# A change to a kernel

A Trainium2 kernel in Tile for eight cores. Each change is traced through the code before it is run; then its result is given, and at the end why.

## The inputs

From the reference program:

~~~python
D_MODEL = 1024
BATCH = 1
SEQ = 256
DEPTH = 2
N_HEADS = 16
HEAD_DIM = D_MODEL // N_HEADS
N_KV_GROUPS = 4
HEADS_PER_GROUP = N_HEADS // N_KV_GROUPS
N_BRANCH = 3
CMP_LEN = 32
CMP_STRIDE = 16
CMP_HIDDEN = 4 * HEAD_DIM
SLC_LEN = 64
SLC_TOP_N = 16
WINDOW = 512
Q_BLOCK = 64
D_FF = 2816
CONV_WIDTH = 3
RMS_EPS = 1e-6
NEG_INF = -1e30
FORCE_SCORE = 1e30
kernel_name = "yoco_shortconv_nsa_macaron_trunk"
_drawn_inputs = setup_float32
def setup_float32(seed: int = 0) -> dict:
    key = jax.random.key(0)
    ks = jax.random.split(key, 20)
    f32 = jnp.float32
    D = D_MODEL
    n_a = DEPTH // 2
    n_b = DEPTH - n_a
    kv_cols = N_BRANCH * 2 * N_KV_GROUPS * HEAD_DIM
    def dense(k, shape, fan_in):
        return jax.random.normal(k, shape, f32) * fan_in ** -0.5
    def small(k, shape, s):
        return jax.random.normal(k, shape, f32) * s
    return {
        "x": jax.random.normal(ks[0], (BATCH, SEQ, D), f32),
        "c": jax.random.normal(ks[1], (BATCH, D), f32),
        "ada_w": dense(ks[2], (DEPTH, D, 9 * D), D),
        "ada_b": small(ks[3], (DEPTH, 9 * D), 0.01),
        "norm_g": 1.0 + small(ks[4], (DEPTH, 3, 2, D), 0.05),
        "ffn_w_in": dense(ks[5], (DEPTH, 2, D, 2 * D_FF), D),
        "ffn_w_out": dense(ks[6], (DEPTH, 2, D_FF, D), D_FF),
        "a_w_in": dense(ks[7], (n_a, D, 3 * D), D),
        "a_conv": dense(ks[8], (n_a, CONV_WIDTH, D), CONV_WIDTH),
        "a_w_out": dense(ks[9], (n_a, D, D), D),
        "kv_norm_g": 1.0 + small(ks[10], (D,), 0.05),
        "kv_ada_w": dense(ks[11], (D, 2 * D), D),
        "kv_ada_b": small(ks[12], (2 * D,), 0.01),
        "kv_w": dense(ks[13], (D, kv_cols), D),
        "cmp_pos": small(ks[14], (2, CMP_LEN, HEAD_DIM), 0.1),
        "cmp_w1": dense(ks[15], (2, CMP_LEN * HEAD_DIM, CMP_HIDDEN), CMP_LEN * HEAD_DIM),
        "cmp_w2": dense(ks[16], (2, CMP_HIDDEN, HEAD_DIM), CMP_HIDDEN),
        "b_w_in": dense(ks[17], (n_b, D, N_HEADS * HEAD_DIM + N_BRANCH * N_HEADS), D),
        "b_w_out": dense(ks[18], (n_b, N_HEADS * HEAD_DIM, D), N_HEADS * HEAD_DIM),
    }
def setup_float32(seed=0):
    import zlib
    import numpy as np
    out = dict(_drawn_inputs(seed))
    spreads = {}
    factors = {'ada_b': 2.838, 'kv_norm_g': 3.079, 'kv_ada_b': 8.0, 'cmp_pos': 9.158}
    for name, (base, spread) in spreads.items():
        noise = np.random.default_rng([zlib.crc32(name.encode()), seed]).standard_normal(out[name].shape)
        drawn = base * np.exp(spread * noise) if base else spread * noise
        out[name] = jnp.asarray(drawn.astype(out[name].dtype))
    for name, factor in factors.items():
        out[name] = (out[name] * factor).astype(out[name].dtype)
    return out
def setup_inputs():
    return {k: jnp.asarray(v).astype(jnp.bfloat16) for k, v in setup_float32(0).items()}
~~~

## The kernel

This version passes the check below.

~~~python
import math
import concourse.bass as bass
from concourse import mybir
BF = mybir.dt.bfloat16
F32 = mybir.dt.float32
ALU = mybir.AluOpType
ACT = mybir.ActivationFunctionType
AX = mybir.AxisListType
GROUPS = [list(range(8))]
W8 = ("core_a", "core_b", "hbm")
D = 1024
NEG = -1e30
EPS = 1e-6
def input_shard_spec():
    return {
        "ffn_w_out": (None, None, W8, None),
        "a_w_out": (None, W8, None),
        "b_w_out": (None, W8, None),
        "a_conv": (None, None, W8),
        "kv_ada_w": (None, W8),
        "cmp_w1": ("hbm", None, None),
        "cmp_w2": ("hbm", None, None),
        "cmp_pos": ("hbm", None, None),
    }
class K:
    def __init__(self, tc, ins, outs):
        self.tc, self.nc = tc, tc.nc
        full = lambda v: v[tuple(slice(None) for _ in v.shape)]
        self.ins = {k: full(v) for k, v in ins.items()}
        self.out = full(outs[0])
    def t(self, shape, dt, name, pool=None):
        return (pool or self.cp).tile(shape, dt, name=name)
    def ps(self, tag, shape, dt=F32):
        return self.pp[tag].tile(shape, dt, name="ps_" + tag)
    def load(self, out, in_):
        return self.nc.sync.dma_start(out=out, in_=in_)
    def exchange(self, dst, src, pace=0, **pat):
        cc = self.cc
        sem = self.sems.pop(0)
        inc = cc.remote_dma_broadcast_einops(dst, src, remote_sem=sem, **pat)
        if pace and self.queue:
            self.pump(pace, self.nc.gpsimd.nop())
        cc.wait_inc(sem, inc, acquire=[dst])
    def buffers(self):
        self.yr = [[self.t([128, 1024], BF, f"y_rcv{a}{i}") for i in range(2)] for a in range(2)]
        self.hr = [[self.t([128, 8, 8, 16], BF, f"h_rcv{a}{i}") for i in range(2)] for a in range(2)]
        self.kr = [self.t([128, 8, 8, 16], BF, f"k_rcv{a}") for a in range(2)]
        self.mr = {(l, s): self.t([128, 8, 3], F32, f"m_rcv{l}{s}") for l in range(2) for s in range(3)}
        self.mkr = self.t([128, 8, 2], F32, "mk_rcv")
        self.cr = self.t([128, 8, 16], BF, "c_rcv")
        every = self.yr[0] + self.yr[1] + self.hr[0] + self.hr[1] + self.kr + list(self.mr.values()) + [self.mkr, self.cr]
        full = lambda v: v[tuple(slice(None) for _ in v.shape)]
        return [full(v) for v in every]
    def sigmoid(self, out, z, scale=1.0):
        nc = self.nc
        nc.vector.tensor_scalar_max(out, z, -40.0 / scale)
        nc.scalar.activation(out, out, ACT.Exp, scale=-scale)
        nc.scalar.activation(out, out, ACT.Ln, bias=1.0)
        return nc.scalar.activation(out, out, ACT.Exp, scale=-1.0)
    def rsqrt(self, y, ss):
        self.nc.scalar.activation(y, ss, ACT.Ln, scale=1.0 / D, bias=self.eps[:])
        self.nc.scalar.activation(y, y, ACT.Exp, scale=-0.5)
    def load_vecs(self):
        nc, ins = self.nc, self.ins
        v1 = self.t([128, 128], BF, "v1")
        v2 = self.t([128, 128], BF, "v2")
        v3 = self.t([128, 128], BF, "v3")
        rows = lambda ap, n: ap.rearrange(n + " (c q) -> (" + n + " c) q", q=128)
        v0 = self.t([8, 128], BF, "v0")
        self.load(v0[:], rows(ins["c"], "b"))
        self.v = (v0, v1, v2, v3)
    def load_vecs2(self):
        ins = self.ins
        v0, v1, v2, v3 = self.v
        rows = lambda ap, n: ap.rearrange(n + " (c q) -> (" + n + " c) q", q=128)
        self.load(v1[0:96, :], ins["norm_g"].rearrange("l s j (c q) -> (l s j c) q", q=128))
        self.load(v2[0:72, :], rows(ins["ada_b"][0:1], "b"))
    def load_late_vecs(self):
        ins, v3 = self.ins, self.v[3]
        rows = lambda ap, n: ap.rearrange(n + " (c q) -> (" + n + " c) q", q=128)
        for out, in_ in (
            (v3[0:72, :], rows(ins["ada_b"][1:2], "b")),
            (v3[72:80, :], ins["kv_norm_g"].rearrange("(c q) -> c q", q=128)),
            (v3[80:96, :], ins["kv_ada_b"].rearrange("(c q) -> c q", q=128)),
            (v3[96:99, :], ins["a_conv"][0]),
            (v3[99:115, :], ins["cmp_pos"].rearrange("k (j l) d -> (k j) (l d)", l=2)),
        ):
            self.load(out, in_)
    def consts(self):
        nc = self.nc
        ident = self.t([128, 128], BF, "ident")
        nc.gpsimd.memset(ident[:], 0.0)
        nc.gpsimd.affine_select(out=ident[:], in_=ident[:], compare_op=ALU.not_equal, fill=1.0, base=0, pattern=[[-1, 128]], channel_multiplier=1)
        self.ident = ident
        self.eps = self.t([128, 1], F32, "eps")
        nc.vector.memset(self.eps[:], EPS)
        self.ones = self.t([128, 128], BF, "ones")
        nc.vector.memset(self.ones[:], 1.0)
        selr = self.t([128, 16], F32, "selr")
        nc.vector.reduce_sum(selr[:], ident[:].rearrange("p (r j) -> p j r", j=16), axis=AX.X)
        self.identf = self.t([6, 6], F32, "identf")
        nc.vector.tensor_copy(self.identf[:], ident[0:6, 0:6])
        self.sel = self.t([128, 16], BF, "sel")
        nc.vector.tensor_copy(self.sel[:], selr[:])
    def late_consts(self):
        nc = self.nc
        mask = self.t([128, 128], BF, "mask")
        nc.gpsimd.memset(mask[:], 0.0)
        nc.gpsimd.affine_select(out=mask[:], in_=mask[:], compare_op=ALU.is_ge, fill=NEG, base=0, pattern=[[-1, 128]], channel_multiplier=1)
        self.mask = mask
        self.cmask = []
        for a in range(2):
            m = self.t([128, 16], BF, f"cmask{a}")
            nc.gpsimd.memset(m[:], 0.0)
            nc.gpsimd.affine_select(out=m[:], in_=m[:], compare_op=ALU.is_ge, fill=NEG, base=a * 128 - 31, pattern=[[-16, 16]], channel_multiplier=1)
            self.cmask.append(m)
        yield
        self.valid = self.t([128, 1], F32, "valid")
        nc.gpsimd.memset(self.valid[:], 1.0)
        nc.gpsimd.affine_select(out=self.valid[:], in_=self.valid[:], compare_op=ALU.is_ge, fill=0.0, base=-31, pattern=[[0, 1]], channel_multiplier=1)
        it = self.t([128, 544], F32, "iota")
        nc.gpsimd.iota(it[:, 0:256], pattern=[[1, 256]], base=0, channel_multiplier=0, allow_small_or_imprecise_dtypes=True)
        nc.gpsimd.iota(it[:, 256:512], pattern=[[1, 256]], base=0, channel_multiplier=0, allow_small_or_imprecise_dtypes=True)
        nc.gpsimd.iota(it[:, 512:528], pattern=[[16, 16]], base=31, channel_multiplier=0, allow_small_or_imprecise_dtypes=True)
        nc.gpsimd.iota(it[:, 528:544], pattern=[[1, 16]], base=1, channel_multiplier=0, allow_small_or_imprecise_dtypes=True)
        yield
        P = nc.gpsimd
        slope = self.t([128, 16], F32, "slope")
        nc.scalar.activation(slope[:], it[:, 528:544], ACT.Exp, scale=-0.5 * math.log(2.0))
        own = self.t([128, 2], F32, "slope_own")
        nc.vector.tensor_copy(own[:], slope[:, bass.ds(self.pid_v * 2, 2)])
        hi = self.t([128, 2], BF, "slope_hi")
        P.tensor_copy(hi[:], own[:])
        lo = self.t([128, 2], BF, "slope_lo")
        P.tensor_tensor(lo[:], own[:], hi[:], ALU.subtract)
        self.qa, self.ka = [], []
        for j in range(2):
            q = self.t([128, 256], BF, f"qa{j}")
            k = self.t([128, 528], BF, f"ka{j}")
            nc.gpsimd.memset(q[:], 0.0)
            nc.gpsimd.memset(k[:], 0.0)
            r = 64 if j == 0 else 0
            for off, s in ((0, hi), (32, lo)):
                P.tensor_copy(q[r + off:r + off + 1, :], s[r + off:r + off + 1, j:j + 1].to_broadcast([1, 256]))
                P.tensor_copy(k[r + off:r + off + 1, :], it[r + off:r + off + 1, 0:528])
            self.qa.append(q)
            self.ka.append(k)
            yield
    def q(self, us, out, in_):
        self.queue.append((us, out, in_, self.need))
    def pump(self, us, after=None):
        while self.queue and (us > 0 or self.queue[0][3] <= self.hb + 1):
            t, out, in_, _ = self.queue.pop(0)
            i = self.load(out, in_)
            if after is not None:
                self.tc.add_manual_dep(i.ins, after.ins.name, mybir.DependencyInfo(mybir.DependencyClass.Sync, mybir.DependencyReason.DATA), reason="load pacing")
            us -= t
    def load_ada(self, layer, sub):
        w = self.ap_.tile([128, 8, 384], BF, name="ada_w")
        src = self.ins["ada_w"][layer].rearrange("(k p) f -> p k f", p=128)
        for k in range(0, 8, 4):
            self.q(1.2, w[:, k:k + 4], src[:, k:k + 4, bass.ds(self.pid_s * 384 + sub * 3072, 384)])
        self.ada_w[layer, sub] = w
    def load_ffn(self, layer, i):
        nc, ins = self.nc, self.ins
        w = self.ap_.tile([128, 8, 2, 352], BF, name="win")
        src = ins["ffn_w_in"][layer, i].rearrange("(k p) f -> p k f", p=128)
        for g in range(2):
            for k in range(0, 8, 4):
                self.q(1.1, w[:, k:k + 4, g, :], src[:, k:k + 4, bass.ds(self.pid_s * 352 + g * 2816, 352)])
        wo = self.ap_.tile([128, 3, D], BF, name="wout")
        self.q(0.8, wo[:, 0, :], ins["ffn_w_out"][layer, i, 0:128])
        self.q(0.8, wo[:, 1, :], ins["ffn_w_out"][layer, i, 128:256])
        self.q(0.7, wo[0:96, 2, :], ins["ffn_w_out"][layer, i, 256:352])
        return w, wo
    def load_conv(self):
        ins = self.ins
        w = self.t([128, 8, 3, 128], BF, "wconv")
        src = ins["a_w_in"][0].rearrange("(k p) f -> p k f", p=128)
        for j in (1, 2, 0):
            for k in range(0, 8, 4):
                self.q(0.75, w[:, k:k + 4, j, :], src[:, k:k + 4, bass.ds(self.pid_s * 128 + j * 1024, 128)])
        wo = self.t([128, 1, D], BF, "wconvo")
        self.q(0.8, wo[:, 0, :], ins["a_w_out"][0])
        return w, wo
    def load_kv(self):
        ins = self.ins
        wa = self.t([128, 8, 256], BF, "kvada")
        for k in range(0, 8, 4):
            self.q(0.8, wa[:, k:k + 4], ins["kv_ada_w"].rearrange("(k p) f -> p k f", p=128)[:, k:k + 4])
        src = ins["kv_w"].rearrange("(k p) f -> p k f", p=128)
        g = (self.pid_s // 2) * 64
        wk = self.t([128, 8, 2, 64], BF, "wk")
        wv = self.t([128, 8, 2, 64], BF, "wv")
        wc = self.t([128, 8, 64], BF, "wc")
        self.kvq = []
        self.kvq.append((0.8, wc[:], src[:, :, bass.ds(g + (self.pid_s % 2) * 256, 64)]))
        for b in range(2):
            self.kvq.append((0.8, wk[:, :, b, :], src[:, :, bass.ds(g + (b + 1) * 512, 64)]))
            self.kvq.append((0.8, wv[:, :, b, :], src[:, :, bass.ds(g + (b + 1) * 512 + 256, 64)]))
        w1 = self.t([128, 16, 256], BF, "cmpw1")
        for j in range(0, 16, 4):
            self.kvq.append((0.8, w1[:, j:j + 4], ins["cmp_w1"][0].rearrange("(j p) h -> p j h", p=128)[:, j:j + 4]))
        w2 = self.t([128, 2, 64], BF, "cmpw2")
        self.kvq.append((0.2, w2[:], ins["cmp_w2"][0].rearrange("(j p) h -> p j h", p=128)))
        return wa, wk, wv, wc, w1, w2
    def load_nsa(self):
        ins = self.ins
        src = ins["b_w_in"][0].rearrange("(k p) f -> p k f", p=128)
        wq = self.t([128, 8, 128], BF, "wq")
        for k in range(0, 8, 4):
            self.q(0.75, wq[:, k:k + 4], src[:, k:k + 4, bass.ds(self.pid_s * 128, 128)])
        wga = self.t([128, 8, 48], BF, "wga")
        self.q(0.6, wga[:], src[:, :, 1024:1072])
        wo = self.t([128, 1, D], BF, "wnsao")
        self.q(0.8, wo[:, 0, :], ins["b_w_out"][0])
        return wq, wga, wo
    def start_late(self):
        self.vt3 = self.vec(3, 115)
    def matvec(self, w, n):
        p = self.ps("sm", [128, n])
        for i in range(n):
            for k in range(8):
                self.nc.tensor.matmul(p[:, i:i + 1], w[:, k, i * 128:(i + 1) * 128], self.sc[:, k:k + 1], start=(k == 0), stop=(k == 7))
        return p
    def mods(self, layer, sub, pace=0):
        nc = self.nc
        V = nc.vector
        kv = (layer, sub) == (1, 0)
        p = self.matvec(self.ada_w[layer, sub], 3)
        mine = self.t([128, 3], F32, f"modm{layer}{sub}")
        V.tensor_copy(mine[:], p[:])
        every = self.mr[layer, sub]
        self.exchange(every[:], mine[:], 0 if kv else pace, repeat="R p f -> S p R f")
        if kv:
            p = self.matvec(self.w_kv[0], 2)
            mine = self.t([128, 2], F32, "modmk")
            V.tensor_copy(mine[:], p[:])
            self.exchange(self.mkr[:], mine[:], pace, repeat="R p f -> S p R f")
        yield
        m = self.t([128, 24], F32, f"mod{layer}{sub}")
        bias = (self.vt2 if layer == 0 else self.vt3)[:, sub * 24:sub * 24 + 24]
        V.tensor_tensor(m[:], every[:].rearrange("p r f -> p (r f)"), bias, ALU.add)
        gi = ((layer * 3 + sub) * 2) * 8
        A = self.t([128, 8], F32, f"modA{layer}{sub}")
        V.scalar_tensor_tensor(A[:], m[:, 8:16], 1.0, self.vt1[:, gi:gi + 8], ALU.add, ALU.mult)
        gt = self.t([128, 8], F32, f"modG{layer}{sub}")
        V.scalar_tensor_tensor(gt[:], m[:, 16:24], 1.0 if sub == 1 else 0.5, self.vt1[:, gi + 8:gi + 16], ALU.mult, ALU.mult)
        self.M[layer, sub] = A, m[:, 0:8], gt
        if kv:
            m = self.t([128, 16], F32, "modk")
            V.tensor_tensor(m[:], self.mkr[:].rearrange("p r f -> p (r f)"), self.vt3[:, 80:96], ALU.add)
            A = self.t([128, 8], F32, "modAk")
            V.scalar_tensor_tensor(A[:], m[:, 8:16], 1.0, self.vt3[:, 72:80], ALU.add, ALU.mult)
            self.mkv = A, m[:, 0:8]
        yield
    def vec(self, i, n):
        p = self.ps("sm", [128, 128], BF)
        self.nc.tensor.transpose(p[:, 0:n], self.v[i][0:n, :], self.ident[0:n, 0:n])
        o = self.t([128, 128], F32, f"vt{i}")
        self.nc.vector.tensor_copy(o[:, 0:n], p[:, 0:n])
        return o
    def start_c(self):
        c = self.vec(0, 8)
        s = self.t([128, 8], F32, "cs")
        self.sigmoid(s[:], c[:, 0:8])
        self.sc = self.t([128, 8], BF, "sc")
        self.nc.vector.tensor_tensor(self.sc[:], s[:], c[:, 0:8], ALU.mult)
    def start_x(self):
        nc = self.nc
        xf = [self.t([128, D], BF, f"xf{a}") for a in range(2)]
        xo = self.t([32, D], BF, "xo")
        nc.scalar.dma_start(out=xf[0][:], in_=self.ins["x"][0, 0:128])
        self.xf, self.xo = xf, xo
    def start_norm(self, a):
        nc = self.nc
        xa = self.xf[a][:]
        sq = self.wp.tile([128, D], BF, name="x_fin")
        ss = self.t([128, 1], F32, f"x_ss{a}")
        nc.scalar.activation(sq[:], xa, ACT.Square, accum_out=ss[:])
        yield
        r = self.t([128, 1], F32, f"x_r{a}")
        self.rsqrt(r[:], ss[:])
        xn = self.wp.tile([128, D], BF, name="x_out")
        nc.vector.tensor_scalar_mul(xn[:], xa, r[:])
        p = self.ps(("b3", "y0")[a], [128, 8, 128], BF)
        for c in range(8):
            nc.tensor.transpose(p[:, c, :], xn[:, c * 128:(c + 1) * 128], self.ident[:])
        yield
        h = self.t([128, 8, 128], BF, f"xh{a}")
        nc.vector.tensor_copy(h[:, 0:4], p[:, 0:4])
        nc.vector.tensor_copy(h[:, 4:8], p[:, 4:8])
        self.xh.append(h)
        yield
    def start_own(self):
        nc = self.nc
        p = self.ps("sm", [128, 8, 32], BF)
        for c in range(8):
            nc.tensor.transpose(p[:, c, :], self.xo[:, c * 128:(c + 1) * 128], self.ident[0:32, 0:32])
        self.x = []
        for a in range(2):
            x = self.xp[a].tile([128, 8, 16], F32, name=f"x{a}")
            nc.vector.tensor_copy(x[:], p[:, :, 16 * a:16 * a + 16])
            self.x.append(x)
    def start_h(self, a, A, B):
        nc = self.nc
        h = self.hp.tile([128, 8, 128], BF, name="h0")
        self.h0[a] = lambda k: h[:, k, :]
        for c in (0, 2, 1, 4, 3, 6, 5, 7):
            if c % 2 and c < 7:
                nc.scalar.activation(h[:, c, :], self.xh[a][:, c, :], ACT.Identity, scale=A[:, c:c + 1], bias=B[:, c:c + 1])
            else:
                nc.vector.tensor_scalar(h[:, c, :], self.xh[a][:, c, :], A[:, c:c + 1], B[:, c:c + 1], ALU.mult, ALU.add)
    def front_ffn(self, a, h, w, res):
        nc = self.nc
        win = w[0]
        V, S = nc.vector, nc.scalar
        hid = self.wp.tile([128, 3, 128], BF, name="f_h")
        size = (128, 128, 96)
        e = [self.wp.tile([128, 128], F32, name=f"f_e{m}")[0:size[m]] for m in range(3)]
        g = [None] * 3
        gu = [self.wp.tile([128, 128], F32, name=f"f_g{m}")[0:size[m]] for m in range(3)]
        def mm(p, j, m):
            for k in range(8):
                nc.tensor.matmul(p, win[:, k, j, m * 128:m * 128 + size[m]], h(k), start=(k == 0), stop=(k == 7))
        def clamp(m):
            g[m] = self.ps(f"b{m}", [128, 128])[0:size[m]]
            mm(g[m], 0, m)
            V.tensor_scalar_max(gu[m], g[m], -40.0)
        def exp(m):
            S.activation(e[m], gu[m], ACT.Exp, scale=-1.0)
        def ln(m):
            S.activation(e[m], e[m], ACT.Ln, bias=1.0)
        def sig(m):
            S.activation(e[m], e[m], ACT.Exp, scale=-1.0)
        def up(m):
            u = self.ps(("b3", "y1", "b0")[m], [128, 128])[0:size[m]]
            mm(u, 1, m)
            return u
        def gate(m, u):
            V.tensor_tensor(gu[m], gu[m], u, ALU.mult)
        def mul(m):
            V.tensor_tensor(hid[0:size[m], m], e[m], gu[m], ALU.mult)
        clamp(0)
        exp(0)
        clamp(1)
        yield
        ln(0)
        exp(1)
        clamp(2)
        sig(0)
        yield
        ln(1)
        u0 = up(0)
        yield
        exp(2)
        sig(1)
        gate(0, u0)
        u1 = up(1)
        yield
        ln(2)
        mul(0)
        u2 = up(2)
        gate(1, u1)
        yield
        sig(2)
        mul(1)
        yield
        gate(2, u2)
        mul(2)
        yield
        res.extend([(hid[:, 0, :], 128), (hid[:, 1, :], 128), (hid[0:96, 2, :], 96)])
    def front_conv(self, a, h, w, res):
        nc = self.nc
        def mm(p, j):
            for k in range(8):
                nc.tensor.matmul(p, w[0][:, k, j, :], h(k), start=(k == 0), stop=(k == 7))
        if a == 0:
            self.cv = self.t([128, 258], F32, "conv_v")
            nc.vector.memset(self.cv[:, 0:2], 0.0)
        V = nc.vector
        pc = self.ps("b0", [128, 128])
        mm(pc[:], 1)
        cs = self.wp.tile([128, 128], F32, name="c_s")
        nc.scalar.copy(cs[:], pc[:])
        pu = self.ps("b1", [128, 128])
        mm(pu[:], 2)
        o = 128 * a
        v = self.cv
        V.tensor_tensor(v[:, o + 2:o + 130], cs[:], pu[:], ALU.mult)
        yield
        pb = self.ps("b2", [128, 128])
        mm(pb[:], 0)
        y = self.wp.tile([128, 128], F32, name="c_y")
        cw = self.vt3[:, 96:99]
        V.tensor_scalar_mul(y[:], v[:, o:o + 128], cw[:, 0:1])
        yield
        V.scalar_tensor_tensor(y[:], v[:, o + 1:o + 129], cw[:, 1:2], y[:], ALU.mult, ALU.add)
        yield
        V.scalar_tensor_tensor(y[:], v[:, o + 2:o + 130], cw[:, 2:3], y[:], ALU.mult, ALU.add)
        b = self.wp.tile([128, 128], BF, name="c_b")
        V.tensor_tensor(b[:], y[:], pb[:], ALU.mult)
        yield
        self.spin(2)
        res.append((b[:], 128))
    def kv_dup(self):
        nc = self.nc
        wa, wk, wv, wc, w1, w2 = self.w_kv
        self.vtok = self.t([128, 2, 2, 64], BF, "vtok")
        self.kvc = self.t([128, 256], BF, "kvc")
        self.wkd = self.t([128, 8, 2, 2, 64], BF, "wkd")
        self.wcd = self.t([128, 8, 2, 64], BF, "wcd")
        for j in range(2):
            nc.gpsimd.tensor_copy(self.wcd[:, :, j, :], wc[:])
            nc.gpsimd.tensor_copy(self.wkd[:, :, :, j, :], wk[:])
        self.pos = self.t([128, 16], BF, "posb")
        nc.gpsimd.tensor_copy(self.pos[:], self.vt3[:, 99:115])
    def kv_dup2(self):
        self.w2d = self.t([128, 2, 2, 64], BF, "w2d")
        for j in range(2):
            self.nc.gpsimd.tensor_copy(self.w2d[:, :, j, :], self.w_kv[5][:])
    def kv_src(self, a, h):
        nc = self.nc
        o = 128 * a
        pc = self.ps(f"b{a}", [128, 128])
        for k in range(8):
            nc.tensor.matmul(pc[:], self.wcd[:, k].rearrange("p j d -> p (j d)"), h(k), start=(k == 0), stop=(k == 7))
        nc.scalar.copy(self.kvc[0:64, o:o + 128], pc[0:64])
        if a == 0:
            nc.vector.tensor_copy(self.kvc[64:128, 0:127], pc[64:128, 1:128])
        else:
            nc.vector.tensor_copy(self.kvc[64:128, 127:255], pc[64:128])
    def kv_proj(self, a, h):
        nc = self.nc
        wv = self.w_kv[2]
        o = 128 * a
        pk = self.ps("y0", [128, 2, 128])
        for b in range(2):
            for k in range(8):
                nc.tensor.matmul(pk[:, b, :], self.wkd[:, k, b].rearrange("p j d -> p (j d)"), h(k), start=(k == 0), stop=(k == 7))
        yield
        pv = self.ps("y1", [128, 128])
        for k in range(8):
            nc.tensor.matmul(pv[:], wv[:, k].rearrange("p b d -> p (b d)"), h(k), start=(k == 0), stop=(k == 7))
        yield
        for j in range(2):
            s = slice(64 * j, 64 * j + 64)
            dst = self.ka[j][s, 0:512].rearrange("p (b t) -> p b t", b=2)[:, :, o:o + 128]
            if j == 0:
                nc.vector.tensor_copy(dst, pk[s])
            else:
                nc.scalar.copy(dst, pk[s])
        vT = self.wp.tile([128, 128], BF, name="v_T")
        nc.vector.tensor_copy(vT[:], pv[:])
        yield
        pt = self.ps("sm", [128, 128], BF)
        nc.tensor.transpose(pt[:], vT[:], self.ident[:])
        nc.scalar.copy(self.vtok[:, a].rearrange("p b d -> p (b d)"), pt[:])
        yield
    def kv_cmp(self):
        nc = self.nc
        wa, wk, wv, wc, w1, w2 = self.w_kv
        w2d, pos = self.w2d, self.pos
        pb = self.ps("sm", [128, 2])
        for m in range(2):
            for j in range(16):
                nc.tensor.matmul(pb[:, m:m + 1], w1[:, j, m * 128:(m + 1) * 128], pos[:, j:j + 1], start=(j == 0), stop=(j == 15))
        bias = self.t([128, 2], F32, "cmpb")
        nc.vector.tensor_copy(bias[:], pb[:])
        yield
        ph = self.ps("sm", [128, 2, 16])
        for m in range(2):
            for j in range(16):
                nc.tensor.matmul(ph[:, m, 0:15], w1[:, j, m * 128:(m + 1) * 128], self.kvc[:, 2 * j:2 * j + 225:16], start=(j == 0), stop=(j == 15))
        x = self.t([128, 2, 16], F32, "cmp_x")
        nc.vector.memset(x[:], 0.0)
        for m in range(2):
            nc.vector.tensor_scalar_add(x[:, m, 0:15], ph[:, m, 0:15], bias[:, m:m + 1])
        yield
        x2 = self.t([128, 2, 16], F32, "cmp_x2")
        nc.vector.tensor_tensor(x2[:], x[:], x[:], ALU.mult)
        nc.vector.tensor_scalar(x2[:], x2[:], 0.044715, 1.0, ALU.mult, ALU.add)
        nc.vector.tensor_tensor(x2[:], x2[:], x[:], ALU.mult)
        s = self.t([128, 2, 16], F32, "cmp_s")
        self.sigmoid(s[:], x2[:], scale=2.0 * math.sqrt(2.0 / math.pi))
        yield
        hid = self.t([128, 2, 16], BF, "cmp_h")
        nc.vector.tensor_tensor(hid[:], s[:], x[:], ALU.mult)
        po = self.ps("sm", [128, 16])
        for m in range(2):
            nc.tensor.matmul(po[:], w2d[:, m].rearrange("p j d -> p (j d)"), hid[:, m, :], start=(m == 0), stop=(m == 1))
        mine = self.t([128, 16], BF, "cmp_mine")
        nc.vector.memset(mine[:], 0.0)
        nc.vector.tensor_copy(mine[:, 0:15], po[:, 0:15])
        self.exchange(self.cr[:], mine[:], repeat="R p f -> S p R f")
        yield
    def kv_steps(self, h):
        proj = [self.kv_proj(b, h[b]) for b in range(2)]
        cmp = self.kv_cmp()
        for b in range(2):
            self.kv_src(b, h[b])
        next(cmp)
        yield
        for g in (cmp, proj[0], proj[0], cmp, proj[0], cmp, proj[1], proj[1], proj[1], proj[0], proj[1]):
            next(g)
            yield
    def cmp_out(self):
        nc = self.nc
        every = self.cr
        two = self.t([128, 2, 16], BF, "cmp_two")
        nc.vector.tensor_copy(two[:], every[:, bass.ds((self.pid_v // 2) * 2, 2), :])
        for j in range(2):
            s = slice(64 * j, 64 * j + 64)
            nc.vector.tensor_copy(self.ka[j][s, 512:528], two[s, 0, :])
        pv = self.ps("sm", [16, 64], BF)
        nc.tensor.transpose(pv[:], two[0:64, 1, :], self.ident[0:64, 0:64])
        self.vcmp = self.t([16, 64], BF, "vcmp")
        nc.vector.tensor_copy(self.vcmp[:], pv[:])
    def front_nsa(self, a, h, w, res):
        nc = self.nc
        wq, wga, wo = w
        o = 128 * a
        n = a + 1
        nk = 128 * n
        V, S = nc.vector, nc.scalar
        pq = self.ps("b2" if a == 0 else "y0", [128, 128])
        for k in range(8):
            nc.tensor.matmul(pq[:], wq[:, k, :], h(k), start=(k == 0), stop=(k == 7))
        V.tensor_scalar_mul(self.qa[0][0:64, o:o + 128], pq[0:64, :], 0.125)
        S.activation(self.qa[1][64:128, o:o + 128], pq[64:128, :], ACT.Copy, scale=0.125)
        yield
        nm = self.wp.tile([128, 3, 2], F32, name="n_m")
        sm = self.wp.tile([128, 3, 2], F32, name="n_s")
        p = self.wp.tile([128, 2, 528], BF, name="n_p")
        sc = [None, None]
        def score(j):
            sc[j] = self.ps(f"b{j}", [128, 2, 256])
            for b in range(2):
                nc.tensor.matmul(sc[j][:, b, 0:nk], self.qa[j][:, o:o + 128], self.ka[j][:, 256 * b:256 * b + nk], start=True, stop=False)
                nc.tensor.matmul(sc[j][:, b, o:o + 128], self.ident[:], self.mask[:], start=False, stop=True)
            V.reduce_max(nm[:, 1:3, j], sc[j][:, :, 0:nk], axis=AX.X, negate=True)
        def exp1(j, b):
            S.activation(p[:, j, 256 * b:256 * b + nk], sc[j][:, b, 0:nk], ACT.Exp, bias=nm[:, 1 + b, j:j + 1], accum_out=sm[:, 1 + b, j:j + 1])
        pT = [self.wp.tile([128, 5, 128], BF, name=f"n_pT{j}") for j in range(2)]
        def turn(j):
            pt = self.ps(f"b{2 + j}", [128, 4, 128], BF)
            for b in range(2):
                for i in range(n):
                    nc.tensor.transpose(pt[:, b * n + i, :], p[:, j, 256 * b + 128 * i:256 * b + 128 * i + 128], self.ident[:])
            if j == 0:
                V.tensor_copy(pT[j][:, 0:2 * n], pt[:, 0:2 * n])
            else:
                S.copy(pT[j][:, 0:2 * n], pt[:, 0:2 * n])
        pc = [None]
        def score_cmp():
            pc[0] = self.ps("b3" if a == 0 else "sm", [128, 2, 16])
            for j in range(2):
                nc.tensor.matmul(pc[0][:, j, :], self.qa[j][:, o:o + 128], self.ka[j][:, 512:528], start=True, stop=False)
                nc.tensor.matmul(pc[0][:, j, :], self.ident[:], self.cmask[a][:], start=False, stop=True)
            V.reduce_max(nm[:, 0, :], pc[0][:], axis=AX.X, negate=True)
        def exps_cmp():
            for j in range(2):
                S.activation(p[:, j, 512:528], pc[0][:, j, :], ACT.Exp, bias=nm[:, 0, j:j + 1], accum_out=sm[:, 0, j:j + 1])
        score(0)
        score(1)
        if a == 0:
            exp1(0, 0)
            exp1(0, 1)
        yield
        if a == 1:
            exp1(0, 0)
            exp1(0, 1)
            score_cmp()
        else:
            self.wg = self.t([128, 8, 3, 2], BF, "wg")
            V.tensor_copy(self.wg[:], wga[:].rearrange("p k (b i) -> p k b i", b=3)[:, :, :, bass.ds(self.pid_v * 2, 2)])
        pg = self.ps("b3" if a == 0 else "y1", [6, 128])
        for k in range(8):
            nc.tensor.matmul(pg[:], self.wg[:, k].rearrange("p b j -> p (b j)"), h(k), start=(k == 0), stop=(k == 7))
        sgT = self.wp.tile([6, 128], F32, name="n_sg")
        V.tensor_scalar_max(sgT[:], pg[:], -40.0)
        exp1(1, 0)
        if a == 1:
            exps_cmp()
        yield
        exp1(1, 1)
        turn(0)
        yield
        S.activation(sgT[:], sgT[:], ACT.Exp, scale=-1.0)
        turn(1)
        S.activation(sgT[:], sgT[:], ACT.Ln, bias=1.0)
        yield
        S.activation(sgT[:], sgT[:], ACT.Exp, scale=-1.0)
        if a == 0:
            self.cmp_out()
            score_cmp()
            exps_cmp()
        sg = self.ps("sm", [128, 6])
        nc.tensor.transpose(sg[:], sgT[:], self.identf[:])
        yield
        ptc = self.ps("b2", [16, 2, 128], BF)
        for j in range(2):
            nc.tensor.transpose(ptc[:, j, :], p[:, j, 512:528], self.ident[:])
        for j in range(2):
            S.copy(pT[j][0:16, 4], ptc[:, j, :])
        wt = self.wp.tile([128, 3, 2], F32, name="n_w")
        V.tensor_scalar_max(sm[:], sm[:], 1e-30)
        V.reciprocal(sm[:], sm[:])
        V.tensor_tensor(wt[:].rearrange("p b j -> p (b j)"), sm[:].rearrange("p b j -> p (b j)"), sg[:], ALU.mult)
        if a == 0:
            V.tensor_scalar_mul(wt[:, 0, :], wt[:, 0, :], self.valid[:])
        po = self.ps("b3", [128, 3, 2, 64])
        for j in range(2):
            for b in range(2):
                for i in range(n):
                    nc.tensor.matmul(po[:, 1 + b, j, :], pT[j][:, b * n + i, :], self.vtok[:, i, b, :], start=(i == 0), stop=(i == n - 1))
            nc.tensor.matmul(po[:, 0, j, :], pT[j][0:16, 4, :], self.vcmp[:], start=True, stop=True)
        ob = self.wp.tile([128, 3, 2, 64], BF, name="n_ob")
        V.tensor_tensor(ob[:].rearrange("p b j d -> p (b j) d"), po[:].rearrange("p b j d -> p (b j) d"),
                        wt[:].rearrange("p b j -> p (b j)").unsqueeze(2).to_broadcast([128, 6, 64]), ALU.mult)
        yield
        oP = self.ps("sm", [128, 128])
        for b in range(3):
            nc.tensor.matmul(oP[:], ob[:, b].rearrange("p j d -> p (j d)"), self.ident[:], start=(b == 0), stop=(b == 2))
        oT = self.wp.tile([128, 128], BF, name="n_oT")
        S.copy(oT[:], oP[:])
        yield
        res.append((oT[:], 128))
    def send_y(self, a, hid, wo, pace):
        nc = self.nc
        snd = self.sp.tile([128, 2, 512], BF, name="y_snd")
        n = len(hid)
        y = [self.ps(f"y{f}", [128, 512]) for f in range(2)]
        for i in range(n):
            hh, kk = hid[i]
            for f in range(2):
                nc.tensor.matmul(y[f][:], hh, wo[0:kk, i, f * 512:(f + 1) * 512], start=(i == 0), stop=(i == n - 1))
        nc.vector.tensor_copy(snd[:, 0, :], y[0][:])
        nc.scalar.copy(snd[:, 1, :], y[1][:])
        yield
        rcv = self.yr[a][0]
        self.yr[a].reverse()
        self.exchange(rcv[:], snd[:].rearrange("p a b -> p (a b)"), pace, rearrange="R (S t) f -> S (R t) f")
        self.rcv[a] = rcv
    def reduce(self, a):
        r = self.ps("sm", [128, 8, 16])
        for c in range(8):
            self.nc.tensor.matmul(r[:, c, :], self.rcv[a][:, c * 128:(c + 1) * 128], self.sel[:], start=True, stop=True)
        return r
    def sumsq(self, sq):
        ss = self.ps("sm", [128, 16])
        for c in range(8):
            self.nc.tensor.matmul(ss[:], self.ones[:], sq[:, c, :], start=(c == 0), stop=(c == 7))
        r = self.wp.tile([128, 16], F32, name="r_r")
        return ss, r
    def rln(self, ss, r):
        self.nc.scalar.activation(r[:], ss[:], ACT.Ln, scale=1.0 / D, bias=self.eps[:])
    def rexp(self, r):
        self.nc.scalar.activation(r[:], r[:], ACT.Exp, scale=-0.5)
        return r[:].unsqueeze(1).to_broadcast([128, 8, 16])
    def colb(self, v):
        return v.unsqueeze(2).to_broadcast([128, 8, 16])
    def residual(self, a, gate, last):
        nc = self.nc
        r = self.reduce(a)
        sq = self.wp.tile([128, 8, 16], BF, name="y_sq")
        nc.scalar.activation(sq[:], r[:], ACT.Square)
        yg = self.wp.tile([128, 8, 16], F32, name="y_g")
        nc.vector.tensor_tensor(yg[:], r[:], self.colb(gate[:]), ALU.mult)
        yield
        ss, r = self.sumsq(sq)
        self.rln(ss, r)
        yield
        nc.vector.tensor_tensor(yg[:], yg[:], self.rexp(r), ALU.mult)
        yield
        if last:
            x = self.sp.tile([128, 8, 16], BF, name="h_snd")
        else:
            x = self.xp[a].tile([128, 8, 16], F32, name=f"x{a}")
        nc.vector.tensor_tensor(x[:], yg[:], self.x[a][:], ALU.add)
        self.x[a] = x
        yield
    def send_h(self, a, nxt, res):
        nc = self.nc
        mods = self.M[nxt]
        mkv = self.mkv if nxt == (1, 0) else None
        x = self.x[a]
        sq = self.wp.tile([128, 8, 16], BF, name="h_sq")
        nc.scalar.activation(sq[:], x[:], ACT.Square)
        xa = self.wp.tile([128, 8, 16], F32, name="h_xa")
        nc.vector.tensor_tensor(xa[:], x[:], self.colb(mods[0][:]), ALU.mult)
        yield
        ss, r = self.sumsq(sq)
        yield
        self.rln(ss, r)
        stats = self.rexp(r)
        res.append(self.send_mod(self.next_h(a), xa, stats, mods[1], self.hb == 8))
        if mkv:
            xk = self.wp.tile([128, 8, 16], F32, name="h_xk")
            nc.vector.tensor_tensor(xk[:], x[:], self.colb(mkv[0][:]), ALU.mult)
            res.append(self.send_mod(self.kr[a], xk, stats, mkv[1], False))
    def next_h(self, a):
        self.hr[a].reverse()
        return self.hr[a][0]
    def send_mod(self, every, xa, stats, B, paced):
        nc = self.nc
        nc.vector.tensor_tensor(xa[:], xa[:], stats, ALU.mult)
        h = self.sp.tile([128, 8, 16], BF, name="h_snd")
        nc.vector.tensor_tensor(h[:], xa[:], self.colb(B), ALU.add)
        self.exchange(every[:].rearrange("p r c t -> p r (c t)"), h[:].rearrange("p c t -> p (c t)"), paced * self.budget, repeat="R p f -> S p R f")
        return lambda k: every[:, :, k, :]
    def finish(self, a):
        nc = self.nc
        xb = self.x[a]
        every = self.next_h(a)
        self.exchange(every[:].rearrange("p r c t -> p r (c t)"), xb[:].rearrange("p c t -> p (c t)"), repeat="R p f -> S p R f")
        yield
        o = self.wp.tile([128, 8, 128], BF, name="x_out")
        xr = self.wp.tile([128, 8, 128], BF, name="x_fin")
        for i in range(2):
            src = every[:, :, 4 * i:4 * i + 4, :].rearrange("p r c t -> p c r t")
            dst = xr[:, 4 * i:4 * i + 4, :].rearrange("p c (r t) -> p c r t", r=8)
            if i == 0:
                nc.vector.tensor_copy(dst, src)
            else:
                nc.scalar.copy(dst, src)
        for i in range(2):
            p = self.ps(f"b{2 * a + i}", [128, 4, 128], BF)
            for c in range(4):
                nc.tensor.transpose(p[:, c, :], xr[:, 4 * i + c, :], self.ident[:])
            if i == 0:
                nc.vector.tensor_copy(o[:, 0:4], p[:])
            else:
                nc.scalar.copy(o[:, 4:8], p[:])
        nc.sync.dma_start(out=self.out[0, a * 128:(a + 1) * 128, :], in_=o[:].rearrange("p c q -> p (c q)"))
    def front(self, i, a, h):
        l, s, kind, w = self.stages[i]
        hid = []
        yield from kind(a, h, w, hid)
        yield from self.send_y(a, hid, w[-1], self.budget if a == 1 or i + 1 == len(self.stages) else 0)
    def chain(self, i, a, res):
        l, s = self.stages[i][:2]
        nxt = self.stages[i + 1][:2] if i + 1 < len(self.stages) else None
        yield from self.residual(a, self.M[l, s][2], not nxt)
        if nxt:
            yield from self.send_h(a, nxt, res)
        else:
            yield from self.finish(a)
    def spin(self, n):
        p = self.ps("sm", [128, 512])
        for i in range(n):
            self.nc.tensor.matmul(p[:].rearrange("p (a b) -> p a b", a=4), self.ones[:], self.ident[:].unsqueeze(1).to_broadcast([128, 4, 128]), start=True, stop=True)
    def weave(self, pattern, keep=None, **gens):
        for c in pattern:
            next(keep if c == "G" else gens[c], None)
        for g in gens.values():
            for _ in g:
                pass
    def run(self):
        nc, tc = self.nc, self.tc
        self.pid_s = nc.sync.partition_id()
        self.pid_v = nc.vector.partition_id()
        self.queue, self.ada_w, self.rcv, self.M = [], {}, [None, None], {}
        self.mkv = None
        self.budget = 4.8
        nc.scalar.preload_act_table_set("natural_log_exp_and_others")
        self.start_x()
        self.load_vecs()
        self.need, self.hb = 0, -9
        self.load_ada(0, 0)
        for _ in range(2):
            self.pump(0.01)
        self.load(self.xf[1][:], self.ins["x"][0, 128:256])
        self.load_vecs2()
        w00 = self.load_ffn(0, 0)
        self.pump(0.01)
        self.load_late_vecs()
        for a in range(2):
            self.q(0.1, self.xo[16 * a:16 * a + 16, :], self.ins["x"][0, bass.ds(self.pid_s * 16 + a * 128, 16), :])
        self.need = 0
        self.load_ada(0, 1)
        self.need = 2
        wc = self.load_conv()
        self.load_ada(0, 2)
        self.need = 4
        w01 = self.load_ffn(0, 1)
        self.load_ada(1, 0)
        self.need = 6
        self.w_kv = self.load_kv()
        w10 = self.load_ffn(1, 0)
        self.load_ada(1, 1)
        self.queue += [(*v, 7) for v in self.kvq]
        self.need = 8
        wn = self.load_nsa()
        self.load_ada(1, 2)
        self.need = 9
        w11 = self.load_ffn(1, 1)
        self.consts()
        self.stages = [
            (0, 0, self.front_ffn, w00),
            (0, 1, self.front_conv, wc),
            (0, 2, self.front_ffn, w01),
            (1, 0, self.front_ffn, w10),
            (1, 1, self.front_nsa, wn),
            (1, 2, self.front_ffn, w11),
        ]
        E = mybir.EngineType
        with tc.manual_schedule(engines={E.PE, E.Pool, E.SP, E.DVE, E.Activation}):
            shared = self.buffers()
            with tc.collective(replica_groups=GROUPS, shared_outs=shared, sems=34) as cc:
                self.cc, self.sems = cc, list(cc.sems)
                self.main()
    def main(self):
        self.xh, self.h0 = [], [None, None]
        norm = [self.start_norm(a) for a in range(2)]
        next(norm[0])
        self.start_c()
        next(norm[0])
        next(norm[0])
        mod = self.mods(0, 0, 8.0)
        next(norm[1])
        next(mod)
        self.vt1 = self.vec(1, 96)
        self.vt2 = self.vec(2, 72)
        next(norm[1])
        self.spin(2)
        next(mod)
        self.start_h(0, *self.M[0, 0][0:2])
        h = self.h0
        def begin():
            next(norm[1])
            yield
            self.start_h(1, *self.M[0, 0][0:2])
            yield
            self.start_own()
        hkv = [None, None]
        n = len(self.stages)
        late = self.late_consts()
        next(late)
        done = iter(())
        prev, mod = None, done
        for i in range(n):
            for a in range(2):
                res = []
                self.hb = 2 * i + a
                f = self.front(i, a, h[a])
                if self.hb == 7:
                    self.kv_dup()
                pat = "CFCFFCFFCMFCFCCFF" if self.hb == 4 else "FCFCFCFCMFCFCFCF"
                if i == 1:
                    pat = "FCFCFCCFMCCCFF" if a == 0 else "CCFCFCFMCFCCFF"
                if (i, a) == (n - 1, 1):
                    pat = "FCFCFCFCCFFFFF"
                if i == 0 and a == 0:
                    pat = "FFFFFCFFCFC"
                if self.hb == 8:
                    pat = "KKFCKCCKKCMCKCCFKKKFFKKFGFFGFFKF"
                    g = self.front(i, 1, lambda k, r=res: r[0](k))
                if self.hb == 9:
                    f = g
                    pat = "FCFCFCFCFMCFCCFF"
                c = self.chain(*prev, res) if prev else begin()
                self.weave(pat, F=f, C=c, M=mod, K=kv if self.hb == 8 else done, keep=g if self.hb == 8 else None)
                if res:
                    h[prev[1]] = res[0]
                    if len(res) > 1:
                        hkv[prev[1]] = res[1]
                if (i, a) == (0, 1):
                    self.start_late()
                    next(late)
                if a == 1 and i in (0, 1, 2):
                    next(late, None)
                    if i == 2:
                        self.weave("", L=late)
                prev, mod = (i, a), done
                if a == 0 and i + 1 < n:
                    mod = self.mods(*self.stages[i + 1][:2], self.budget)
                    next(mod)
                if self.hb == 7:
                    kv = self.kv_steps(hkv)
                    self.kv_dup2()
        self.weave("", C=self.chain(*prev, []))
def kernel(tc, ins, outs):
    k = K(tc, ins, outs)
    PS = bass.MemoryType.PSUM
    with tc.tile_pool(name="cp", bufs=1) as cp, tc.tile_pool(name="ap", bufs=2) as ap_, tc.tile_pool(name="wp", bufs=2) as wp, \
            tc.tile_pool(name="sp", bufs=3) as sp, tc.tile_pool(name="hp", bufs=2) as hp, \
            tc.tile_pool(name="xp0", bufs=2) as xp0, tc.tile_pool(name="xp1", bufs=2) as xp1, \
            tc.tile_pool(name="ps_b", bufs=1, space=PS) as pb, tc.tile_pool(name="ps_s", bufs=2, space=PS) as psm:
        k.cp, k.ap_, k.wp, k.sp, k.hp, k.xp = cp, ap_, wp, sp, hp, (xp0, xp1)
        k.pp = {"b0": pb, "b1": pb, "b2": pb, "b3": pb, "y0": pb, "y1": pb, "sm": psm}
        k.run()
~~~

## The check

Each version is built for the chip and then run in the instruction-level simulator with its race detector on. The run must end, and the outputs must be finite and agree with the reference within bounds. A version can fail by a data race, a semaphore race, a deadlock, NaN or inf, wrong values, a read of memory that it has not written, or a refusal by the build. The simulator fills memory that was never written with NaN and refuses most reads of bytes that still belong to an earlier tile. Tile gives a tile its slot at its first write; tiles of one tag take their slots in the order in which the code first writes them, while other ready work may be reordered; a deadlock over slots is found when the kernel is built.

## Change 1, to the kernel above

~~~diff
--- before.py
+++ after.py
@@ -434,12 +434,12 @@
         nc = self.nc
         wv = self.w_kv[2]
         o = 128 * a
-        pk = self.ps("y0", [128, 2, 128])
+        pk = self.ps("y0" if a == 0 else "b3", [128, 2, 128])
         for b in range(2):
             for k in range(8):
                 nc.tensor.matmul(pk[:, b, :], self.wkd[:, k, b].rearrange("p j d -> p (j d)"), h(k), start=(k == 0), stop=(k == 7))
         yield
-        pv = self.ps("y1", [128, 128])
+        pv = self.ps("y1" if a == 0 else "b2", [128, 128])
         for k in range(8):
             nc.tensor.matmul(pv[:], wv[:, k].rearrange("p b d -> p (b d)"), h(k), start=(k == 0), stop=(k == 7))
         yield
@@ -501,7 +501,7 @@
             self.kv_src(b, h[b])
         next(cmp)
         yield
-        for g in (cmp, proj[0], proj[0], cmp, proj[0], cmp, proj[1], proj[1], proj[1], proj[0], proj[1]):
+        for g in (cmp, proj[0], proj[0], proj[1], proj[1], cmp, proj[0], cmp, proj[1], proj[0], proj[1]):
             next(g)
             yield
     def cmp_out(self):
@@ -574,7 +574,7 @@
         else:
             self.wg = self.t([128, 8, 3, 2], BF, "wg")
             V.tensor_copy(self.wg[:], wga[:].rearrange("p k (b i) -> p k b i", b=3)[:, :, :, bass.ds(self.pid_v * 2, 2)])
-        pg = self.ps("b3" if a == 0 else "y1", [6, 128])
+        pg = self.ps("y0" if a == 0 else "y1", [6, 128])
         for k in range(8):
             nc.tensor.matmul(pg[:], self.wg[:, k].rearrange("p b j -> p (b j)"), h(k), start=(k == 0), stop=(k == 7))
         sgT = self.wp.tile([6, 128], F32, name="n_sg")
@@ -854,7 +854,7 @@
                 if i == 0 and a == 0:
                     pat = "FFFFFCFFCFC"
                 if self.hb == 8:
-                    pat = "KKFCKCCKKCMCKCCFKKKFFKKFGFFGFFKF"
+                    pat = "KKFCKCKKKCKCMCKKCCFFKFKFGFFGFFKF"
                     g = self.front(i, 1, lambda k, r=res: r[0](k))
                 if self.hb == 9:
                     f = g
~~~

### Trace

1. The diff, hunk by hunk.
 - `kv_proj`: for a=1, `pk` moves from tag y0 to b3 and `pv` from y1 to b2; a=0 is unchanged. Shapes [128,2,128] and [128,128] F32 are 1 KiB and 512 B per partition.
 - `kv_steps`: the order becomes cmp, p0, p0, p1, p1, cmp, p0, cmp, p1, p0, p1.
 - `front_nsa`: for a=0, `pg` [6,128] moves from b3 to y0.
 - The `hb == 8` pattern changes, which alters the interleaving of K, F, C and G.

2. Do the generators still run dry correctly? `kv_proj` yields four times; p0 occurs four times and p1 four times. `kv_cmp` yields four times: one `next(cmp)` plus three entries. The new pattern has K at positions 1, 2, 5, 7, 8, 9, 11, 15, 16, 21, 23, 31, which is 12 and matches the 12 yields. F occurs ten times (3, 19, 20, 22, 24, 26, 27, 29, 30, 32), for eight NSA yields, one in `send_y`, and the end. C occurs seven times (4, 6, 10, 12, 14, 17, 18): four residual yields, two in `send_h`, and the end. No bare `next` exhausts.

3. Schedule by position: 1 `kv_src` and bias; 2 `ph`; 3 `pq` (b2); 5 p0 `pk` (y0); 7 p0 `pv` (y1); 8 p1 `pk` (b3); 9 p1 `pv` (b2); 11 sigmoid; 15 p0 copies; 16 `po` and cmp exchange; 18 `send_h` exchange; 19 scores; 20 `pg` (y0); 21 p1 copies; 22 `turn(0)` (b2); 23 p0 transpose; 24 `turn(1)` (b3); 25 G `pq` (y0); 26 `cmp_out`, `score_cmp` (b3); 27 `ptc` (b2), `po` (b3); 28 G scores; 30 y0, y1; 31 p1 transpose.

4. Can a single-slot tag deadlock under the manual order? Follow each tag.
 - b2: `pq` is read by Vector and Scalar at 3, p1 `pv` is written at 9 and read at 21, `turn(0)` is written at 22 and copied there, `ptc` follows at 27.
 - b3: p1 `pk` at 8 is read at 21; the next b3 write is `turn(1)` at 24, then `pc`, then `po`, each read before the next. The old `pg` in b3 at 20 would have fallen inside 8–21; it now sits in y0.
 - y0: p0 `pk` at 5 is read at 15; `pg` at 20 is read by `V.tensor_scalar_max(sgT[:], pg[:], -40.0)` in the same step; G `pq` at 25; `send_y` at 30.
 - y1: p0 `pv` at 7 is read at 15; next write at 30.
 Every old reader is emitted before the new first write, so no cycle forms.

5. Tag sm has two slots. Is one held too long? `send_h` writes `ss` at 17 and `rln` reads it at 18; nothing lies between. `po` at 16 is copied in its own step. `sg` at 26 is read at 27, and `cmp_out`'s `pv` before it is read at once. The oldest holder is always read before a third tile's write.

6. Are the keys and values ready? F's `score(0)` at 19 reads `ka` columns 0:128 and 256:384, written by p0's copies at 15. G's scores at 28 read 0:256 and 256:512; p1's copies come at 21. F at 27 needs `vtok[:, 0]` (23). `vtok[:, 1]` comes at 31, and G needs it only at `hb == 9`. `cmp_out` at 26 follows the exchange at 16.

7. Tag `v_T` has two buffers: p0 written at 15, p1 at 21, read at 23 and 31. Two live tiles fit exactly.

8. The compression exchange at 16 now precedes the `send_h` exchange at 18; formerly it came after. Does that cross semaphores or receive buffers? `sem = self.sems.pop(0)` gives each call its own semaphore, and all cores run the same program order. `cr` is written only once; `hr` reuse still rests on the h-to-y exchange chain, unchanged. G's `r[0]` is filled at 18, before its first use at 25.

9. PSUM rules: both `pk` groups share one bank, but group b=0 finishes before b=1's start. The Trainium skill on PSUM says a first matmul clears bits, not data, so the finished half survives. The p1 copies read `pk` from Vector on partitions 0–63 and Scalar on 64–127, different quadrants. Every tile fits 2 KiB, and the eight banks are unchanged. Operands remain PSUM reads by Vector and Scalar, which are legal.

10. Nothing reached a failure. The riskiest new access is p1's `pk` held in b3 from 8 to 21; it is closed by `pg = self.ps("y0" if a == 0 else "y1", [6, 128])` and by the copies at 21 preceding `turn(1)`. The forecast is a pass.

Verdict before the run: it passes the check (chance of passing: 92 in 100).

### Result

The version passed the check.

## Why change 1 passed

A near version deadlocked:

~~~text
concourse.bass_interp.DeadlockException: Deadlock detected!
Tile ps_b3_1895 (needed by I-1896, InstMatmult from kernel.py::579) is waiting for a slot of tag 'ps_b3' (without tag= or offset=, a tile's tag is its name) of pool 'ps_b' (bufs=1); all of that tag's slots are held by ps_b3_1796.
If the tiles on a line above must be live at the same time, raise bufs= for their tag or give some of them another tag.
Core 0, ins I-1897, InstMatmult from kernel.py::579 deadlocked waiting for instruction I-1896, InstMatmult from kernel.py::579 to start in instruction I-1897
[cut]
~~~

From that version to this one:

~~~diff
--- before.py
+++ after.py
@@ -575,5 +575,5 @@
             self.wg = self.t([128, 8, 3, 2], BF, "wg")
             V.tensor_copy(self.wg[:], wga[:].rearrange("p k (b i) -> p k b i", b=3)[:, :, :, bass.ds(self.pid_v * 2, 2)])
-        pg = self.ps("b3" if a == 0 else "y1", [6, 128])
+        pg = self.ps("y0" if a == 0 else "y1", [6, 128])
         for k in range(8):
             nc.tensor.matmul(pg[:], self.wg[:, k].rearrange("p b j -> p (b j)"), h(k), start=(k == 0), stop=(k == 7))
@@ -855,5 +855,5 @@
                     pat = "FFFFFCFFCFC"
                 if self.hb == 8:
-                    pat = "KKFCKCKKKCKCMCKKCCFFFKKFGFFGFFKF"
+                    pat = "KKFCKCKKKCKCMCKKCCFFKFKFGFFGFFKF"
                     g = self.front(i, 1, lambda k, r=res: r[0](k))
                 if self.hb == 9:
~~~

The risky place is the single-slot tag `b3` at `hb == 8`. The second token block's `pk` is written there at the 8th character of the pattern and is not released until the 10th K copies it into `self.ka`. That K is the 21st character here and the 22nd in the near version.

In the near version `pg` also took `b3` at character 20. Its matmul therefore needs a slot that the later Vector and Scalar copies of `pk` free. On Vector, `V.tensor_scalar_max(sgT[:], pg[:], -40.0)` is emitted before that copy and needs `pg`, so a cycle closes. The message states the rule: `ps_b3_1895` waits for a slot of a `bufs=1` tag held by `ps_b3_1796`. It places the waiting matmul at line 579, which by the diff's line numbers is the matmul of `pg`. The holder is then the second block's `pk`, the last tile to take `b3` before it.

Here `self.ps("y0" if a == 0 else "y1", [6, 128])` moves `pg` to `y0`, whose first-block `pk` is copied at character 15.

The other differing line moves a K before the fourth F. In the near order `turn(0)` would take `b2` at character 21, before `pv` is copied at 22, which is likely a second cycle (not run). In the new order the copy at 21 precedes `turn(0)` at 22 and `turn(1)` at 24.

On a chip. No chip run of this version is shown, and a pass in the simulator leaves that open.

The trace in hindsight. Step 4 decided it: it placed the second block's `pk` in `b3` from 8 to 21, said that the old `pg` at 20 "would have fallen inside 8–21", and put `turn(0)` after the `pv` copy. The near version's message bears out the `b3` hazard. Recounting the pattern gives 12 K, 10 F and 7 C, at the positions listed. 

Step 8's statement that `hr` reuse "still rests on the h-to-y exchange chain" was asserted without quoting that chain. The pass settles it only for the simulator's check. The `b2` conflict in the near order was not met in its run.

To carry over. When a hand-written interleaving keeps a PSUM tile live longer in a `bufs=1` tag, list each later first write to that tag and check that the holder's last read is emitted before it and before any reader of the new tile on the same engine.
